# A change to a kernel

A Trainium2 kernel in raw Bass. Each change is traced through the code before it is run; then its result is given, and at the end why.

## The inputs

From the reference program:

~~~python
D_MODEL = 2048
BATCH = 1
SEQ = 512
DEPTH = 1
N_META = 16
CHUNK = 64
META_PAD = CHUNK - N_META
MLSTM_HEADS = 8
QK_HEAD_DIM = D_MODEL // 16
V_HEAD_DIM = D_MODEL // 8
D_QK = MLSTM_HEADS * QK_HEAD_DIM
D_V = MLSTM_HEADS * V_HEAD_DIM
D_CONV = D_MODEL
CONV_WIDTH = 31
PEER_HEADS = 8
PEER_KEYS = 128
PEER_EXPERTS = PEER_KEYS * PEER_KEYS
PEER_TOPK = 16
PEER_QDIM = 256
PEER_HALF = PEER_QDIM // 2
PEER_BLOCK = 128
FORGET_BIAS = 3.0
LOG_ZERO_GATE = -1.0e4
EPS = 1e-6
SEG_SIZES = (D_QK, D_QK, D_V, D_V, MLSTM_HEADS, MLSTM_HEADS, MLSTM_HEADS, MLSTM_HEADS, 2 * D_CONV, 2 * D_MODEL)
SPLIT_POINTS = tuple(sum(SEG_SIZES[:i + 1]) for i in range(len(SEG_SIZES) - 1))
D_IN_TOTAL = sum(SEG_SIZES)
kernel_name = 'hybrid_mlstm_conformer_peer_encoder'
_drawn_inputs = setup_inputs
def setup_inputs(seed: int = 0) -> dict:
    key = jax.random.key(seed)
    ks = jax.random.split(key, 20)
    def nrm(kk, shape, scale):
        return jax.random.normal(kk, shape, jnp.float32) * scale
    f_f0 = SPLIT_POINTS[4]
    f_b0 = SPLIT_POINTS[6]
    b_in = nrm(ks[4], (DEPTH, D_IN_TOTAL), 0.02)
    b_in = b_in.at[:, f_f0:f_f0 + MLSTM_HEADS].add(FORGET_BIAS).at[:, f_b0:f_b0 + MLSTM_HEADS].add(FORGET_BIAS)
    return {
        'x': nrm(ks[0], (BATCH, SEQ, D_MODEL), 1.0),
        'meta_tokens': nrm(ks[1], (N_META, D_MODEL), 1.0),
        'norm1_w': 1.0 + nrm(ks[2], (DEPTH, D_MODEL), 0.02),
        'w_in': nrm(ks[3], (DEPTH, D_MODEL, D_IN_TOTAL), D_MODEL ** -0.5),
        'b_in': b_in,
        'mlstm_norm_w': 1.0 + nrm(ks[5], (DEPTH, D_V), 0.02),
        'w_mlstm_out': nrm(ks[6], (DEPTH, D_V, D_MODEL), D_V ** -0.5),
        'conv_w': nrm(ks[7], (DEPTH, CONV_WIDTH, D_CONV), CONV_WIDTH ** -0.5),
        'conv_b': nrm(ks[8], (DEPTH, D_CONV), 0.02),
        'conv_ln_w': 1.0 + nrm(ks[9], (DEPTH, D_CONV), 0.02),
        'conv_ln_b': nrm(ks[10], (DEPTH, D_CONV), 0.02),
        'w_conv_out': nrm(ks[11], (DEPTH, D_CONV, D_MODEL), D_CONV ** -0.5),
        'b_conv_out': nrm(ks[12], (DEPTH, D_MODEL), 0.02),
        'w_o': nrm(ks[13], (DEPTH, D_MODEL, D_MODEL), D_MODEL ** -0.5),
        'norm2_w': 1.0 + nrm(ks[14], (DEPTH, D_MODEL), 0.02),
        'peer_w_q': nrm(ks[15], (DEPTH, D_MODEL, PEER_HEADS * PEER_QDIM), D_MODEL ** -0.5),
        'peer_sub_keys': nrm(ks[16], (DEPTH, 2, PEER_KEYS, PEER_HALF), PEER_HALF ** -0.5),
        'peer_u': nrm(ks[17], (DEPTH, PEER_EXPERTS, D_MODEL), D_MODEL ** -0.5),
        'peer_v': nrm(ks[18], (DEPTH, PEER_EXPERTS, D_MODEL), 0.5),
        'final_norm_w': 1.0 + nrm(ks[19], (D_MODEL,), 0.02),
    }
def setup_inputs(seed=0):
    import zlib
    import numpy as np
    out = dict(_drawn_inputs(seed))
    spreads = {}
    factors = {}
    for name, (base, spread) in spreads.items():
        noise = np.random.default_rng([zlib.crc32(name.encode()), seed]).standard_normal(out[name].shape)
        drawn = base * np.exp(spread * noise) if base else spread * noise
        out[name] = jnp.asarray(drawn.astype(out[name].dtype))
    for name, factor in factors.items():
        out[name] = (out[name] * factor).astype(out[name].dtype)
    return out
~~~

## The kernel

This version passes the check below. Parts that the changes do not touch are left out, as marked.

~~~python
from contextlib import ExitStack
import numpy as np
import concourse.bass as bass
from concourse import mybir
F32 = mybir.dt.float32
F32R = mybir.dt.float32r
U32 = mybir.dt.uint32
ALU = mybir.AluOpType
ACT = mybir.ActivationFunctionType
AX = mybir.AxisListType
ds = bass.ds
P = 128
D = 2048
KT = D // P
NM = 16
T = 512
L = T + NM
HALF = L // 2
TT = T // P
NH = 8
CW = 31
KEYS = 128
# ... lines 23 to 27 left out
NB_A1, NB_A2, NB_16, NB_E = 6 * NH, 4 * KT, 16, 128
A1, A2 = 0, NB_A1
B1 = A2 + NB_A2
B2 = B1 + NB_16
C1 = B2 + NB_16
# ... lines 33 to 49 stand in the diff
P_W = 1280
OUT_V = 11
OUT_SQUARES = [[], [], [], [0, 1, 2, 3], [4, 5, 6, 7], [8, 9], [10, 11], [12, 13]]
OUT_ORDER = [0, 1, 11, 2, 3, 12, 4, 5, 13, 6, 7, 14, 8, 9, 15, 10]
def encoder_block(nc, xT, w_proj, w_gate, b_gate, w_mo, w_co, w_o, w_q, u_blocks, v_blocks, cols,
# ... lines 55 to 58 left out
    h_dram = nc.dram_tensor("h_scratch", (P, KT * T), F32, kind="Internal").ap()
    z_dram = nc.dram_tensor("z_scratch", (NB_E, P, NT), F32, kind="Internal").ap()
    g_dram = nc.dram_tensor("g_scratch", (NT // CH, P, KEYS * CH), F32, kind="Internal").ap()
# ... lines 62 to 64 left out
    def place(name, shape, dt, offset=None):
        size = 4 * int(np.prod(shape[1:]))
        where = at[0] if offset is None else offset
        t = nc.alloc_sbuf_tensor_at(name, shape, dt, offset=where)
        if offset is None:
            at[0] += (size + 31) // 32 * 32
        return t
# ... lines 72 to 79 left out
    col = place("columns", [P, 9, KT], F32)
    N1W, N2W, FNW, MNW, CB, LNW, LNB, BCO, EPSC = range(9)
    bias = place("bias_proj", [P, NB_A1 + NB_A2], F32)
    nbias = place("neg_bias_o", [P, NB_A1], F32)
    cw_at = at[0]
    cw = place("conv_w", [P, KT * CW], F32)
    sk_at = at[0]
    sk = place("sub_keys", [P, 2, KEYS], F32)
    ones = place("ones", [P, P], F32)
    ident = place("ident", [P, P], F32)
    iota = place("iota", [P, P], F32)
    cT = place("c_cols", [P, 2, TT, NH], F32)
# ... lines 92 to 97 stand in the diff
    R2 = place("r2", [P, KT, T], F32)
    dd = at[0]
    assert nc.sbuf_usable_end - dd >= 35000, nc.sbuf_usable_end - dd
    def lay(start, items):
        made, where = [], start
        for name, shape, dt in items:
            made.append(place(name, shape, dt, where))
            where += (4 * int(np.prod(shape[1:])) + 31) // 32 * 32
        return made, where
# ... lines 107 to 128 left out
    row = 4 * T
    side, e6 = lay(e5, [(f"side{u}", [P, T], F32) for u in range(2)])
    assert e6 <= dd + 8 * row
    rsB = place("rstd_b", [P, T], F32, dd + 8 * row)
    SQ, e6 = lay(dd + 9 * row, [(f"square{u}", [P, T], F32) for u in range(4)])
    (tmpB, qry0, ssum), e6 = lay(e6, [(n, [P, T], F32) for n in ("tmp_b", "qry0", "square_sum")])
# ... lines 135 to 148 left out
    assert e8 <= dd, (e8, dd)
    (EQ, GA, EI), e9 = lay(dd + 2 * row, [("eq", [P, P * TOPK], F32), ("ga", [P, TT, PH * TOPK], F32), ("ei", [P, TT, P], F32)])
# ... lines 151 to 165 stand in the diff
    assert e12 <= dd
    GB, UG = [GB0, GB1], [UG0, UG1, UG2]
# ... lines 168 to 174 stand in the diff
    (XLO, VG2), e13 = lay(xl_at, [("x_lo_o", [P, KT, NT], F32R), ("v_row2", [P, D], F32)])
    assert e13 <= raw_at
# ... lines 177 to 179 left out
    GG, ZG, VG = [GG0, GG1], [ZG0, ZG1], [VG0, VG1, VG2]
    for end in (e, e4, e5, e6, e7, e9, e11, e14):
        assert end <= nc.sbuf_usable_end, (end - dd, nc.sbuf_usable_end - dd)
    with ExitStack() as ctx:
        bk = [ctx.enter_context(nc.psum_tensor(f"bank{i}", [P, 512], F32)) for i in range(8)]
        A = bk[3:]
        o_bank = [[bk[0], A[0]], [bk[2], bk[1]]]
        x_banks = [bk[2], A[0], A[3], A[4]]
        def sem(name):
            return ctx.enter_context(nc.semaphore(name))
# ... lines 190 to 196 left out
        x_lo = sem("x_lo_done")
        x_free = sem("x_tile_free")
        v_step = sem("v_step")
        turns = [sem("turns_v"), sem("turns_p"), sem("turns_t")]
        const_ld = sem("const_loaded")
        x_ld = [sem(f"x_loaded{i}") for i in range(4)]
        pool_const = sem("pool_const")
        sq_rdy = sem("square_ready")
        sq_pair = sem("squares_paired")
        ss_use = sem("square_used")
# ... lines 207 to 209 left out
        rt_rdy = sem("root_ready")
# ... lines 211 to 238 left out
        h_st, o_ld = sem("h_stored"), sem("h_reloaded")
        sc_rdy, sc_use = sem("scores_ready"), sem("scores_used")
# ... lines 241 to 246 stand in the diff
        hot_rdy = sem("one_hots_ready")
        g_mm = sem("g_ready")
        g_ev = sem("g_copied")
        g_add = sem("g_added")
        g_st = [sem("g_stored0"), sem("g_stored1")]
# ... lines 252 to 257 left out
        ix_rdy = sem("pair_indices_ready")
# ... lines 259 to 261 left out
        xr_w, xr_rdy, xr_ev = sem("x_weighted"), sem("x_turned"), sem("x_rows_ready")
        ug_ld = [sem(f"u_row_loaded{s}") for s in range(VSLOT)]
        ug_dot = sem("u_row_dotted")
        zp_act = sem("z_pairs_act")
        vg_ld = [sem(f"v_row_loaded{s}") for s in range(VSLOT)]
        vg_use = sem("v_row_added")
        hg_ld = sem("h_rows_loaded")
        at_rdy, at_add = sem("v_sums_turned"), sem("v_sums_added")
        v_root = sem("final_root_ready")
        tq_rdy, tq_sum = sem("v_token_squares"), sem("v_token_squares_added")
        ts_rdy, ts_root = sem("v_token_sum_ready"), sem("v_token_root_ready")
        tr_root, tail_rdy = sem("v_token_rstd_ready"), sem("v_token_out_ready")
        out_weighted = sem("out_weighted")
# ... lines 275 to 286 stand in the diff
            eng.dma_start(GG[par][:, :, :], g_dram[:, :, ds(g * (GJ * CH), GJ * CH)].rearrange("c p n -> p c n")
# ... lines 288 to 291 left out
        def _(sp):
# ... lines 293 to 381 left out
            def z_load(n):
                for u in range(2):
                    sp.wait_ge(w_lo, Z1 + u + 1 + n)
                    sp.dma_start(RAW[u][:, :], u_blocks[ds(n + u, 1), :, :].rearrange("o p n -> (o p) n")
# ... lines 386 to 410 stand in the diff
                    sp.wait_ge(w_lo, n + (O1 + 1))
                    sp.dma_start(RAW[r % 2][:, :], v_blocks[ds(n, 1), :, :].rearrange("o p n -> (o p) n")
                                 ).then_inc(w_loaded[r % 2], 16)
                    if more and r == 3:
                        sp.wait_ge(x_lo, 16 * gg + (8 * par + 88))
                        group_load(sp, 2 * gg + (par + 2), par, zg_ld, gg_ld)
            with sp.Fori(0, 7) as gg:
                for par in range(2):
                    out_blocks(gg, par, True)
# ... lines 420 to 429 stand in the diff
            for s in range(2):
                sp.wait_ge(z_st[s], 16 * NB_E // 2)
        @block.gpsimd
        def _(pool):
            pool.memset(ones[:], 1.0).then_inc(pool_const, 1)
            pool.memset(ident[:], 0.0).then_inc(pool_const, 1)
            pool.wait_ge(pool_const, 2)
            pool.affine_select(out=ident[:], in_=ident[:], compare_op=ALU.not_equal, fill=1.0, base=0,
# ... lines 438 to 443 stand in the diff
            pool.wait_ge(gv, 7)
# ... lines 445 to 559 left out
            with pool.Fori(0, PH) as i:
                pool.wait_ge(keys_top, 2 * i + 2)
                pool.sem_inc(turns[1], 1)
                for t in range(TT):
                    pool.tensor_tensor(CD[:, t, :].rearrange("p (a b) -> p a b", a=TOPK),
                                       SV0[:, t, :].unsqueeze(2).to_broadcast((P, TOPK, TOPK)),
                                       SV1[:, t, :].unsqueeze(1).to_broadcast((P, TOPK, TOPK)), ALU.add).then_inc(cand_rdy, 1)
            def z_store(n):
                for u in range(2):
                    pool.wait_ge(evac_a, n + (112 + u + 1))
                    pool.dma_start(z_dram[ds(n + u, 1), :, :].rearrange("o p t -> (o p) t"), zs[u][:, :]
# ... lines 571 to 613 stand in the diff
                pool.wait_ge(tq_rdy, q + 1)
                pool.sem_inc(turns[1], 1)
                if q == 0:
                    pool.tensor_copy(msum[:, :], SQ[0][:, :]).then_inc(tq_sum, 1)
                else:
                    pool.wait_ge(tq_sum, q)
                    pool.tensor_tensor(msum[:, :], msum[:, :], SQ[q][:, :], ALU.add).then_inc(tq_sum, 1)
            pool.wait_ge(sq_zero, 3)
            for k in range(KT - 2):
# ... lines 623 to 633 stand in the diff
                pe.matmul(dst, whi, xhi, start=start, stop=False)
# ... lines 635 to 794 left out
            def zone(n, u, free=False):
                blk(Z1 + n, u, [(bk[u], 0, NT)], [[(z_out, n - 1)]], free=free)
# ... lines 797 to 799 left out
            with pe.Fori(1, 3) as i:
                for u in range(2):
                    zone(2 * i + u, u)
# ... lines 803 to 816 stand in the diff
                m.then_inc(tr_rdy, 1)
            pe.sem_inc(g_mm, 2)
            with pe.Fori(0, Z_GATE // 2) as i:
                for u in range(2):
                    zone(2 * i + (Z_LOOK + u), u)
                    for g in range(2):
                        pe.wait_ge(hot_rdy, 4 * i + 2 * u + g + 1)
                        pe.wait_ge(g_ev, 4 * i + 2 * u + g + 1)
# ... lines 825 to 835 left out
            def out_block(n, u, par):
                pe.wait_ge(w_lo, n + (O1 + 3))
                pe.wait_ge(evac_v, 2 * n + (120 - 2))
                for k in range(2):
                    if (u, k) == (1, 1):
                        pe.wait_ge(z_out, NB_E)
                    for jj in range(GJ):
                        wcol = slice(jj * 256 + k * P, jj * 256 + k * P + P)
                        m = mm3(o_bank[u][k][:, 0:NT], WH[u][:, wcol], WL[u][:, wcol],
                                XHO[:, GJ * par + jj, :], XLO[:, GJ * par + jj, :], jj == 0, jj == GJ - 1)
                m.then_inc(w_used, 1)
            def out_group(gg, par):
                pe.wait_ge(x_lo, 80 + 8 * par + 8 + 16 * gg)
                pe.sem_inc(turns[2], 1)
# ... lines 850 to 856 stand in the diff
            pe.wait_ge(x_lo, 80 + KEYS)
# ... lines 858 to 864 stand in the diff
                        m.then_inc(at_rdy, 1)
                if r == 4:
                    pe.wait_ge(at_add, 4)
                    pe.wait_ge(tq_sum, 4)
                    for c in range(4):
# ... lines 870 to 879 stand in the diff
            def hi(n_slot, b, s):
                act.wait_ge(w_loaded[s], n_slot)
                act.wait_ge(w_used, b + 1)
                act.activation(WH[s][:, :], RAW[s][:, :], ACT.Copy).then_inc(w_hi, 1)
# ... lines 884 to 1076 left out
            act.activation(rsB[:, :], A[0][:, :], ACT.Sqrt, bias=col[:, EPSC, 0:1], scale=1.0 / D).then_inc(rt_rdy, 1)
            with act.Fori(0, 4) as i:
                follow(Q1, 2 * i)
# ... lines 1080 to 1087 stand in the diff
                hi2(Z1, n - u, u)
                act.wait_ge(z_out, n + 1)
                act.activation(zs[u][:, :], zs[u][:, :], ACT.Gelu_apprx_tanh).then_inc(evac_a, 1)
# ... lines 1091 to 1094 left out
            act.activation(GA[:, :, :], GA[:, :, :], ACT.Exp).then_inc(sm_exp, 1)
            gelu(3, 1)
# ... lines 1097 to 1127 stand in the diff
            gelu(NB_E - 2, 0)
            def act_hi(par, jj, cnt, sem_, free):
                act.wait_ge(act_rdy, cnt)
                act.wait_ge(sem_, free)
                act.activation(XHO[:, GJ * par + jj, :], ZG[par][:, jj, :], ACT.Copy).then_inc(x_hi, 1)
# ... lines 1133 to 1135 left out
            def out_square(k):
                act.wait_ge(evac_v, 120 + 2 * NB_E - KT + k + 1)
# ... lines 1138 to 1144 stand in the diff
                    act.activation(SQ[q][:, :].rearrange("p (k t) -> p k t", k=4), HG[:, 4 * q:4 * q + 4, :], ACT.Square
                                   ).then_inc(tq_rdy, 1)
            def ogroup(gg, par, more, tail):
                for r in range(8):
# ... lines 1149 to 1157 left out
                    if tail and r == 0:
                        act.wait_ge(x_lo, 80 + 8 * 15)
                    if tail and r == 2:
# ... lines 1161 to 1167 stand in the diff
                ogroup(gg, 1, True, False)
            ogroup(7, 0, True, False)
            ogroup(7, 1, False, True)
# ... lines 1171 to 1177 stand in the diff
        @block.vector
        def _(dve):
# ... lines 1180 to 1187 left out
            def link(ins):
                dve.wait_ge(v_step, step(ins))
# ... lines 1190 to 1558 left out
            def z_scale(n, u, stored):
                dve.wait_ge(w_used, n + (Z1 + 3))
                if stored is not None:
                    dve.wait_ge(z_st[u], stored)
                dve.tensor_tensor(zs[u][:, :], bk[u][:, 0:NT], rsB[:, 0:NT], ALU.mult).then_inc(z_out, 1)
                lo(n + (Z1 + 2), u)
# ... lines 1565 to 1596 left out
            def lookup(t):
                li, lj = look(t, TA, 0, EI), look(t, TB, 1, EJ)
                for u in range(3):
# ... lines 1600 to 1611 stand in the diff
            for part in look(TT - 1, TB, 1, EJ):
                link(part)
# ... lines 1614 to 1669 stand in the diff
                    dve.wait_ge(gg_first[par], 16)
# ... lines 1671 to 1674 left out
                dve.tensor_tensor(z3, z3, GG[par][:, :, jj * CH:jj * CH + CH], ALU.mult).then_inc(act_rdy, 1)
# ... lines 1676 to 1685 left out
            dve.wait_ge(o_ld, 16)
# ... lines 1687 to 1701 stand in the diff
                    n = 8 * g + r
# ... lines 1703 to 1715 stand in the diff
                        dve.wait_ge(hg_ld, 16)
                        for q in range(4):
                            dve.wait_ge(at_rdy, q + 1)
                            g4 = HG[:, 4 * q:4 * q + 4, :]
# ... lines 1720 to 1737 stand in the diff
    import concourse.bacc as bacc
# ... lines 1739 to 1788 left out
~~~

## The check

Each version is built for the chip and then run in the instruction-level simulator with its race detector on. The run must end, and the outputs must be finite and agree with the reference within bounds. A version can fail by a data race, a semaphore race, a deadlock, NaN or inf, wrong values, a read of memory that it has not written, or a refusal by the build. The simulator fills memory that was never written with NaN and refuses most reads of bytes that still belong to an earlier tile.

## Change 1, to the kernel above

~~~diff
--- before.py
+++ after.py
@@ -33,17 +33,23 @@
 Q1 = C1 + NB_16
 Z1 = Q1 + NB_16
 O1 = Z1 + NB_E
-Z_LOOK, Z_GATE, TOK = 16, 48, 8
+Z_LOOK, Z_GATE, TOK = 16, 44, 8
 CH = 32
 GJ = 8
 TG = TT - 1
-NT = TG * P
+N3 = TG * P
+NX = 32
+XG = P // NX
+XP = P // XG
+NT = N3 - NX
+PAIRS = XP + P
 VSLOT = 3
-V_FIRST, V_LAST = 1, 119
+X_FIRST, X_LAST, V_FIRST, V_LAST = 1, 24, 26, 119
+X_FLUSH = 25
 QD = P // 32
 U_A1, U_A2, U_B2, U_C1 = 0, 38, 99, 114
 U_A1_X, U_A2_X, U_B2_X, U_C1_X = 6, 52, B2 + 4, C1 + 4
-D_GATE, D_LATE = 9, 9
+D_GATE, D_LAST = 64, NB_E - 3
 NEXT_TILES = [[0, 1], [2], [3], [4], [5], [6], [7], []]
 F_OFF = [0, 512, 896, 1152]
 B_OFF = [0, 128, 384, 768]
@@ -92,6 +98,8 @@
     cM = place("c_meta", [NM, NH], F32)
     warm = place("table_warm_up", [P, 1], F32)
     rcol = place("rstd_column", [P, 1], F32)
+    rcol_x = place("rstd_column_x", [P, 1], F32)
+    sel = place("pick_token", [P, NX], F32)
     r1 = at[0]
     R1 = place("r1", [P, KT, L], F32)
     r2 = at[0]
@@ -151,15 +159,21 @@
     assert e9 <= dd + 8 * row
     (ixu, ixs, ixf, ixz), e9 = lay(dd + 2 * row, [("ix_j", [P, P], U32), ("ix_group", [P, P], U32), ("ix_row", [P, P], F32),
         ("ix_z", [P, P], F32)])
-    (VI, ZI, GS), e9 = lay(cw_at, [("v_index", [P, P], U32), ("z_index", [P, P], U32), ("gate_pairs", [P, P], F32)])
+    (VI, ZI, GS, VIX, ZIX, GSX), e9 = lay(cw_at, [("v_index", [P, P], U32), ("z_index", [P, P], U32), ("gate_pairs", [P, P], F32),
+        ("v_index_x", [P, XP], U32), ("z_index_x", [P, XP], U32), ("gate_pairs_x", [P, XP], F32)])
     assert e9 <= sk_at
-    ZP = place("z_pairs", [P, P], F32, sk_at)
+    (ZP, ZPX), e9 = lay(sk_at, [("z_pairs", [P, P], F32), ("z_pairs_x", [P, XP], F32)])
+    assert e9 <= sk_at + 8 * KEYS
     (EJ, smx), e9 = lay(dd + 9 * row, [("ej", [P, TT, P], F32), ("smx", [P, TT * PH], F32)])
     zs, e10 = lay(dd, [(f"z_stage{u}", [P, NT], F32) for u in range(2)])
+    (ZIT, VIT), e10 = lay(e10, [("z_index_tile", [P, P], U32), ("v_index_tile", [P, P], U32)])
+    assert e10 <= dd + 2 * row
     (IT, JT, AT), e10 = lay(dd + 2 * row, [(n, [P, NT], F32) for n in ("i_t", "j_t", "a_t")])
     assert e10 <= dd + 8 * row
     hot, e11 = lay(dd + 9 * row, [(f"{n}{s}", [P, 4, P], F32) for s in range(2) for n in ("hot_i", "hot_j")])
     hot_i, hot_j = hot[0::2], hot[1::2]
+    (XRX, rsX), e11 = lay(e11, [("x_rows_x", [P, QD, KT, 32], F32), ("rstd_x", [P, P], F32)])
+    X_AT = lambda k: k % 8 * T + k // 8 * P
     (GB0, UG0, XR), e12 = lay(r1, [("g_chunk0", [P, KEYS * CH], F32), ("u_row0", [P, D], F32), ("x_rows", [P, QD, KT, 32], F32)])
     assert e12 <= r2
     (GB1, UG1, UG2), e12 = lay(r2, [("g_chunk1", [P, KEYS * CH], F32), ("u_row1", [P, D], F32), ("u_row2", [P, D], F32)])
@@ -168,7 +182,7 @@
     (GG0, GG1, VG0), e13 = lay(r1, [(f"g_group{s}", [P, NT // CH, GJ * CH], F32) for s in range(2)] + [("v_row0", [P, D], F32)])
     assert e13 <= r2
     HG = place("h_rows", [P, KT, P], F32, r1 + 8 * GJ * NT)
-    (OUT, ACC), e13 = lay(r2, [("out_sums", [P, KT, NT], F32), ("v_sums", [P, D], F32)])
+    (OUT, ACC), e13 = lay(r2, [("out_sums", [P, KT, N3], F32), ("v_sums", [P, D], F32)])
     assert e13 <= dd
     (XHO, VG1), e13 = lay(xh_at, [("x_hi_o", [P, KT, NT], F32R), ("v_row1", [P, D], F32)])
     assert e13 <= xl_at
@@ -241,6 +255,9 @@
         keys_top, cand_rdy = sem("top_keys_ready"), sem("candidates_ready")
         sm_rdy, sm_exp = sem("softmax_in"), sem("softmax_exp")
         rt_done = sem("routing_done")
+        xi_rdy, xi_ld = sem("x_indices_ready"), sem("x_indices_loaded")
+        hot_i_rdy = sem("one_hots_i_ready")
+        ax_rdy, ax_add, sel_rdy = sem("x_sums_turned"), sem("x_sums_added"), sem("pick_token_ready")
         tr_rdy, tr_ev, tr_ah = sem("tables_turned"), sem("tables_ready"), sem("a_hi_ready")
         z_out = sem("z_scaled")
         z_st = [sem("z_stored0"), sem("z_stored1")]
@@ -275,12 +292,12 @@
         out_rdy, out_rdy_p, out_st = sem("out_ready"), sem("out_ready_pool"), sem("out_stored")
         block = ctx.enter_context(nc.Block())
         def dots(n):
-            if n < Z_LOOK + Z_GATE:
-                q, r = divmod(n - Z_LOOK, 8)
-                return [D_GATE * q + r] + ([D_GATE * q + 8] if r == 7 else [])
-            q, r = divmod(n - Z_LOOK - Z_GATE, 6)
-            p0 = D_GATE * Z_GATE // 8 + D_LATE * q
-            return [p for p in range(p0 + 3 * r // 2, p0 + 3 * (r + 1) // 2) if p < P]
+            g = Z_LOOK + Z_GATE
+            upto = lambda m: (D_GATE * (m - Z_LOOK) // Z_GATE if m <= g else
+                              min(PAIRS, D_GATE + (PAIRS - D_GATE) * (m - g) // (D_LAST + 1 - g)))
+            return range(upto(n), upto(n + 1))
+        def v_uses(p):
+            return p + 1 if p < XP else p + 2
         r1f = R1[:, :, :].rearrange("p k t -> p (k t)")
         def group_load(eng, g, par, z_ld, g_ld):
             eng.dma_start(ZG[par][:, :, :], z_dram[ds(g * GJ, GJ), :, 0:NT].rearrange("j p t -> p j t")).then_inc(z_ld[par], 16)
@@ -386,25 +403,28 @@
                                  ).then_inc(w_loaded[u], 16)
             with sp.Fori(0, (Z_LOOK + 4) // 2) as i:
                 z_load(2 * i)
+            def g_chunk(cc, half):
+                for m in range(2):
+                    z_load(Z_LOOK + 4 + 8 * cc + 4 * half + 2 * m)
+                sp.wait_ge(g_ev, 16 * cc + 8 * half + (8 + 4))
+                sp.dma_start(g_dram[ds(2 * cc + half, 1), :, :].rearrange("o p n -> (o p) n"), GB[half][:, :]
+                             ).then_inc(g_st[half], 16)
             with sp.Fori(0, NT // CH // 2) as cc:
                 for half in range(2):
-                    for m in range(2):
-                        z_load(Z_LOOK + 4 + 8 * cc + 4 * half + 2 * m)
-                    sp.wait_ge(g_ev, 16 * cc + 8 * half + (8 + 4))
-                    sp.dma_start(g_dram[ds(2 * cc + half, 1), :, :].rearrange("o p n -> (o p) n"), GB[half][:, :]
-                                 ).then_inc(g_st[half], 16)
-            with sp.Fori(0, 26) as i:
+                    g_chunk(cc, half)
+            g_chunk(NT // CH // 2, 0)
+            with sp.Fori(0, 28) as i:
                 z_load(Z_LOOK + 4 + Z_GATE + 2 * i)
             for s in range(2):
-                sp.wait_ge(g_st[s], 8 * (NT // CH) + 16)
+                sp.wait_ge(g_st[s], 16 * ((NT // CH + 1 - s) // 2) + 16)
                 sp.wait_ge(z_st[s], 8 * 16)
-            sp.wait_ge(ug_dot, P)
+            sp.wait_ge(ug_dot, PAIRS)
             group_load(sp, 1, 1, zg_first, gg_first)
             sp.wait_ge(h_st, 16)
             h3 = h_dram.rearrange("p (k t) -> p k t", k=KT)
-            sp.dma_start(OUT[:, :, :], h3[:, :, 0:NT]).then_inc(o_ld, 16)
+            sp.dma_start(OUT[:, :, :], h3[:, :, 0:N3]).then_inc(o_ld, 16)
             with sp.Fori(0, 4) as i:
-                z_load(Z_LOOK + 4 + Z_GATE + 52 + 2 * i)
+                z_load(Z_LOOK + 4 + Z_GATE + 56 + 2 * i)
             def out_blocks(gg, par, more):
                 for r in range(8):
                     n = 16 * gg + (8 * par + r)
@@ -420,10 +440,10 @@
             for par in range(2):
                 out_blocks(7, par, False)
             sp.wait_ge(tail_rdy, KT)
-            sp.dma_start(out[:, :, NT:T], HG[:, :, :]).then_inc(out_st, 16)
+            sp.dma_start(out[:, :, N3:T], HG[:, :, :]).then_inc(out_st, 16)
             for k in OUT_ORDER:
                 sp.wait_ge(*((out_rdy, k + 1) if k < OUT_V else (out_rdy_p, k - OUT_V + 1)))
-                sp.dma_start(out[:, k, 0:NT], OUT[:, k, :]).then_inc(out_st, 16)
+                sp.dma_start(out[:, k, 0:N3], OUT[:, k, :]).then_inc(out_st, 16)
             sp.wait_ge(out_st, 16 * KT + 16)
             sp.wait_ge(st_out, 16 * 2 * KT)
             sp.wait_ge(r_st, 64)
@@ -438,6 +458,11 @@
                                pattern=[[-1, P]], channel_multiplier=1).then_inc(pool_const, 1)
             pool.iota(iota[:], pattern=[[1, P]], base=0, channel_multiplier=0,
                       allow_small_or_imprecise_dtypes=True).then_inc(pool_const, 1)
+            pool.wait_ge(pool_const, 3)
+            pool.tensor_tensor(sel[:], ident[:, 0:NX], ident[:, NX:2 * NX], ALU.add).then_inc(sel_rdy, 1)
+            for g in range(2, XG):
+                pool.wait_ge(sel_rdy, g - 1)
+                pool.tensor_tensor(sel[:], sel[:], ident[:, NX * g:NX * g + NX], ALU.add).then_inc(sel_rdy, 1)
             pool.wait_ge(g_row, 2)
             for r, dst in enumerate((gi[:, 0, :], gf[:, 0, :], gi[:, 1, :], gf[:, 1, :])):
                 pool.dma_start(dst, gsb[8 * r:8 * r + 8, :]).then_inc(g_split, 16)
@@ -571,43 +596,56 @@
                                    ).then_inc(z_st[u], 16)
             def u_row(p):
                 pool.indirect_dma_start(UG[p % VSLOT][:, :], None, u_rows.rearrange("j r b a n -> (j r b) (a n)"),
-                                        bass.IndirectOffsetOnAxis(ap=ZI[:, p:p + 1], axis=0)).then_inc(ug_ld[p % VSLOT], 16)
+                                        bass.IndirectOffsetOnAxis(ap=ZIX[:, p:p + 1] if p < XP else ZI[:, p - XP:p - XP + 1], axis=0)
+                                        ).then_inc(ug_ld[p % VSLOT], 16)
             def z_stores(n):
                 pool.wait_ge(evac_a, n + 113)
                 pool.dma_start(z_dram[n, :, :], zs[n % 2][:, :]).then_inc(z_st[n % 2], 16)
-            with pool.Fori(0, Z_LOOK // 2) as i:
+            with pool.Fori(0, 7) as i:
                 z_store(2 * i)
-            pool.wait_ge(ix_rdy, 3)
+            pool.wait_ge(xi_rdy, 2)
+            for g in range(XG):
+                to, at_ = slice(NX * g, NX * g + NX), slice(XP * g, XP * g + XP)
+                pool.dma_start(ZIX[to, :], ZIT[P - NX:P, at_]).then_inc(xi_ld, 16)
+                pool.dma_start(VIX[to, :], VIT[P - NX:P, at_]).then_inc(xi_ld, 16)
+                pool.dma_start(GSX[to, :], GA[P - NX:P, TG - 1, at_]).then_inc(xi_ld, 16)
+            pool.wait_ge(xi_ld, 48 * XG)
             for b in range(QD):
                 pool.wait_ge(ur_st[b], 16 * KEYS)
+            pool.wait_ge(xr_rdy, 8)
+            u_row(0)
+            z_store(Z_LOOK - 2)
+            pool.wait_ge(ix_rdy, 3)
             pool.wait_ge(tr_rdy, 3)
-            for p in range(VSLOT):
+            for p in range(1, VSLOT):
                 u_row(p)
             for n in range(Z_LOOK, NB_E):
                 z_stores(n)
                 for p in dots(n):
-                    if p + VSLOT < P:
+                    if p + VSLOT < PAIRS:
                         pool.wait_ge(ug_dot, p + 1)
                         u_row(p + VSLOT)
                 if n == Z_LOOK + Z_GATE + 1:
                     for s in range(2):
-                        pool.wait_ge(g_st[s], 8 * (NT // CH) + 16)
+                        pool.wait_ge(g_st[s], 16 * ((NT // CH + 1 - s) // 2) + 16)
                         pool.wait_ge(z_st[s], 8 * (Z_LOOK + Z_GATE))
+                    pool.wait_ge(ug_dot, XP)
                     group_load(pool, 0, 0, zg_first, gg_first)
             def v_row(p):
                 pool.indirect_dma_start(VG[p % VSLOT][:, :], None, v_rows.rearrange("g i j d c -> (g i j) (d c)"),
-                                        bass.IndirectOffsetOnAxis(ap=VI[:, p:p + 1], axis=0)).then_inc(vg_ld[p % VSLOT], 16)
+                                        bass.IndirectOffsetOnAxis(ap=VIX[:, p:p + 1] if p < XP else VI[:, p - XP:p - XP + 1], axis=0)
+                                        ).then_inc(vg_ld[p % VSLOT], 16)
             pool.wait_ge(vr_st, 16 * NB_E)
-            pool.wait_ge(ug_dot, P)
+            pool.wait_ge(ug_dot, PAIRS)
             v_row(0)
             pool.wait_ge(w_used, O1 + 2)
             for p in range(1, VSLOT):
                 v_row(p)
-            for p in range(VSLOT, P):
-                pool.wait_ge(vg_use, p - VSLOT + 2)
+            for p in range(VSLOT, PAIRS):
+                pool.wait_ge(vg_use, v_uses(p - VSLOT) + 1)
                 v_row(p)
-            pool.wait_ge(vg_use, P)
-            pool.dma_start(HG[:, :, :], h_dram.rearrange("p (k t) -> p k t", k=KT)[:, :, NT:T]).then_inc(hg_ld, 16)
+            pool.wait_ge(vg_use, v_uses(PAIRS))
+            pool.dma_start(HG[:, :, :], h_dram.rearrange("p (k t) -> p k t", k=KT)[:, :, N3:T]).then_inc(hg_ld, 16)
             pool.wait_ge(x_lo, 80 + 8 * 15)
             pool.memset(ssum[:, :], 0.0).then_inc(sq_zero, 1)
             for q in range(4):
@@ -623,11 +661,11 @@
                 pool.wait_ge(sq_rdy, 3 * KT + k + 1)
                 pool.wait_ge(ss_use, 3 * KT + k - 1)
                 pool.sem_inc(turns[1], 1)
-                pool.tensor_tensor(ssum[:, 0:NT], ssum[:, 0:NT], SQ[k % 4][:, 0:NT], ALU.add).then_inc(ss_use, 1)
+                pool.tensor_tensor(ssum[:, 0:N3], ssum[:, 0:N3], SQ[k % 4][:, 0:N3], ALU.add).then_inc(ss_use, 1)
             pool.wait_ge(v_root, 1)
             for k in range(OUT_V, KT):
                 pool.wait_ge(out_weighted, k - OUT_V + 1)
-                pool.tensor_tensor(OUT[:, k, :], OUT[:, k, :], rsB[:, 0:NT], ALU.mult).then_inc(out_rdy_p, 1)
+                pool.tensor_tensor(OUT[:, k, :], OUT[:, k, :], rsB[:, 0:N3], ALU.mult).then_inc(out_rdy_p, 1)
         @block.tensor
         def _(pe):
             def mm3(dst, whi, wlo, xhi, xlo, start, stop):
@@ -803,14 +841,24 @@
             pe.wait_ge(xr_w, KT)
             for q, bank in enumerate(x_banks):
                 for k in range(4):
-                    m = pe.transpose(bank[:, P * k:P * k + P], r1f[:, (4 * q + k) * T + NT:(4 * q + k) * T + T], ident[:])
+                    m = pe.transpose(bank[:, P * k:P * k + P], r1f[:, (4 * q + k) * T + N3:(4 * q + k) * T + T], ident[:])
                 m.then_inc(xr_rdy, 1)
-            with pe.Fori(3, Z_LOOK // 2) as i:
+            with pe.Fori(3, 6) as i:
+                for u in range(2):
+                    zone(2 * i + u, u)
+            pe.wait_ge(xr_w, 2 * KT)
+            pe.wait_ge(xr_ev, 4)
+            for q, bank in enumerate(x_banks):
+                for k in range(4):
+                    m = pe.transpose(bank[:, P * k:P * k + P], r1f[:, X_AT(4 * q + k):X_AT(4 * q + k) + P], ident[:])
+                m.then_inc(xr_rdy, 1)
+            with pe.Fori(6, Z_LOOK // 2) as i:
                 for u in range(2):
                     zone(2 * i + u, u)
             pe.wait_ge(rt_done, 1)
-            pe.wait_ge(xr_ev, 4)
-            pe.transpose(A[0][:, NT:T], rsB[:, NT:T], ident[:])
+            pe.wait_ge(xr_ev, 8)
+            pe.transpose(A[0][:, N3:T], rsB[:, N3:T], ident[:])
+            pe.transpose(A[1][:, N3:T], rsX[:, :], ident[:])
             for k, src in enumerate((EI, EJ, GA)):
                 for t in range(TG):
                     m = pe.transpose(A[k][:, P * t:P * t + P], src[:, t, :], ident[:])
@@ -850,7 +898,24 @@
                 with pe.Fori(0, 4) as m_:
                     for u in range(2):
                         out_block(16 * gg + 8 * par + 2 * m_ + u, u, par)
-            with pe.Fori(0, KEYS // GJ // 2 - 1) as gg:
+            def x_flush():
+                pe.wait_ge(vg_use, v_uses(XP - 1) + 1)
+                pe.wait_ge(sel_rdy, XG - 1)
+                for k in range(KT):
+                    m = pe.matmul(A[1][:, NX * k:NX * k + NX], ACC[:, P * k:P * k + P], sel[:], start=k == 0, stop=k == KT - 1,
+                                  skip_group_check=True)
+                m.then_inc(ax_rdy, 1)
+            for g in range(4):
+                if g < X_FLUSH // 8:
+                    out_group(g // 2, g % 2)
+                else:
+                    pe.wait_ge(x_lo, 80 + 8 * g + 8)
+                    pe.sem_inc(turns[2], 1)
+                    for r in range(8):
+                        out_block(8 * g + r, r % 2, g % 2)
+                        if 8 * g + r == X_FLUSH:
+                            x_flush()
+            with pe.Fori(2, KEYS // GJ // 2 - 1) as gg:
                 for par in range(2):
                     out_group(gg, par)
             out_group(7, 0)
@@ -858,7 +923,8 @@
             for r in range(8):
                 out_block(120 + r, r % 2, 1)
                 if r == 1:
-                    pe.wait_ge(vg_use, P + 1)
+                    pe.wait_ge(vg_use, v_uses(PAIRS))
+                    pe.wait_ge(ax_add, 1)
                     for q in range(4):
                         for k in range(4):
                             m = pe.transpose(A[1 + q][:, P * k:P * k + P], ACC[:, (4 * q + k) * P:(4 * q + k) * P + P], ident[:])
@@ -870,10 +936,10 @@
                         m = pe.matmul(A[4][:, 0:P], ones[:], msum[:, P * c:P * c + P], start=c == 0, stop=c == 3)
                     m.then_inc(ts_rdy, 1)
             pe.wait_ge(ss_use, 4 * KT - 3)
-            pe.matmul(A[1][:, 0:NT], ones[:], ssum[:, 0:NT], start=True, stop=False)
+            pe.matmul(A[1][:, 0:N3], ones[:], ssum[:, 0:N3], start=True, stop=False)
             for k in range(KT - 2, KT):
                 pe.wait_ge(sq_rdy, 3 * KT + k + 1)
-                m = pe.matmul(A[1][:, 0:NT], ones[:], SQ[k % 4][:, 0:NT], start=False, stop=k == KT - 1)
+                m = pe.matmul(A[1][:, 0:N3], ones[:], SQ[k % 4][:, 0:N3], start=False, stop=k == KT - 1)
             m.then_inc(ss_spread, 1)
         @block.scalar
         def _(act):
@@ -1080,8 +1146,12 @@
             act.wait_ge(h_st, 16)
             act.wait_ge(x_lo, 80)
             for k in range(KT):
-                xk = r1f[:, k * T + NT:k * T + T]
+                xk = r1f[:, k * T + N3:k * T + T]
                 act.activation(xk, xk, ACT.Identity, scale=col[:, N2W, k:k + 1]).then_inc(xr_w, 1)
+            for k in range(KT):
+                act.activation(r1f[:, X_AT(k):X_AT(k) + P].rearrange("p (g t) -> p g t", t=NX),
+                               r1f[:, k * T + NT:k * T + N3].unsqueeze(1).to_broadcast((P, XG, NX)), ACT.Identity,
+                               scale=col[:, N2W, k:k + 1]).then_inc(xr_w, 1)
             with act.Fori(4, 8) as i:
                 follow(Q1, 2 * i)
             def gelu(n, u):
@@ -1097,31 +1167,41 @@
             with act.Fori(2, 4) as i:
                 for u in range(2):
                     gelu(2 * i + u, u)
-            for q, bank in enumerate(x_banks):
-                act.wait_ge(xr_rdy, 4)
-                act.activation(XR[:, :, 4 * q:4 * q + 4, :].rearrange("p a k c -> p k a c"),
-                               bank[:, :].rearrange("p (k a c) -> p k a c", k=4, a=QD), ACT.Copy).then_inc(xr_ev, 1)
-            with act.Fori(4, Z_LOOK // 2) as i:
+            def take_x(dst, n):
+                act.wait_ge(xr_rdy, n)
+                for q, bank in enumerate(x_banks):
+                    act.activation(dst[:, :, 4 * q:4 * q + 4, :].rearrange("p a k c -> p k a c"),
+                                   bank[:, :].rearrange("p (k a c) -> p k a c", k=4, a=QD), ACT.Copy).then_inc(xr_ev, 1)
+            take_x(XR, 4)
+            with act.Fori(4, 6) as i:
+                for u in range(2):
+                    gelu(2 * i + u, u)
+            take_x(XRX, 8)
+            with act.Fori(6, Z_LOOK // 2) as i:
                 for u in range(2):
                     gelu(2 * i + u, u)
             act.wait_ge(tr_rdy, 3)
             act.activation(AT[:, :], A[2][:, 0:NT], ACT.Copy).then_inc(tr_ah, 1)
             act.sem_inc(g_ev, 4)
+            def g_chunk(cc, half):
+                for b in range(4):
+                    gelu(8 * cc + (Z_LOOK + 4 * half + b), b % 2)
+                    for g in range(2):
+                        act.wait_ge(g_mm, 16 * cc + (8 * half + 2 * b + g + 3))
+                        act.wait_ge(g_st[half], 16 * cc + 16)
+                        dst = GB[half][:, :].rearrange("p (j t) -> p t j", t=CH)
+                        act.activation(dst[:, TOK * b + 4 * g:TOK * b + 4 * g + 4, :],
+                                       A[2 * (b % 2) + g][:, :].rearrange("p (t j) -> p t j", t=4), ACT.Copy).then_inc(g_ev, 1)
             with act.Fori(0, NT // CH // 2) as cc:
                 for half in range(2):
-                    for b in range(4):
-                        gelu(8 * cc + (Z_LOOK + 4 * half + b), b % 2)
-                        for g in range(2):
-                            act.wait_ge(g_mm, 16 * cc + (8 * half + 2 * b + g + 3))
-                            act.wait_ge(g_st[half], 16 * cc + 16)
-                            dst = GB[half][:, :].rearrange("p (j t) -> p t j", t=CH)
-                            act.activation(dst[:, TOK * b + 4 * g:TOK * b + 4 * g + 4, :],
-                                           A[2 * (b % 2) + g][:, :].rearrange("p (t j) -> p t j", t=4), ACT.Copy).then_inc(g_ev, 1)
+                    g_chunk(cc, half)
+            g_chunk(NT // CH // 2, 0)
             with act.Fori((Z_LOOK + Z_GATE) // 2, NB_E // 2 - 4) as i:
                 for u in range(2):
                     gelu(2 * i + u, u)
-            act.wait_ge(ug_dot, P)
+            act.wait_ge(ug_dot, PAIRS)
             act.activation(ZP[:, :], ZP[:, :], ACT.Gelu_apprx_tanh, scale=rcol[:, 0:1]).then_inc(zp_act, 1)
+            act.activation(ZPX[:, :], ZPX[:, :], ACT.Gelu_apprx_tanh, scale=rcol_x[:, 0:1]).then_inc(zp_act, 1)
             with act.Fori(NB_E // 2 - 4, NB_E // 2 - 1) as i:
                 for u in range(2):
                     gelu(2 * i + u, u)
@@ -1138,7 +1218,7 @@
                 act.wait_ge(tq_sum, 4)
                 if k >= 4:
                     act.wait_ge(ss_use, 3 * KT + k - 4)
-                act.activation(SQ[k % 4][:, 0:NT], OUT[:, k, :], ACT.Square).then_inc(sq_rdy, 1)
+                act.activation(SQ[k % 4][:, 0:N3], OUT[:, k, :], ACT.Square).then_inc(sq_rdy, 1)
             def token_squares():
                 for q in range(4):
                     act.wait_ge(at_add, q + 1)
@@ -1161,7 +1241,7 @@
                         token_squares()
                     if tail and r == 6:
                         act.wait_ge(ts_rdy, 1)
-                        act.activation(rsB[:, NT:T], A[4][:, 0:P], ACT.Sqrt, bias=col[:, EPSC, 0:1], scale=1.0 / D
+                        act.activation(rsB[:, N3:T], A[4][:, 0:P], ACT.Sqrt, bias=col[:, EPSC, 0:1], scale=1.0 / D
                                        ).then_inc(ts_root, 1)
             with act.Fori(0, 7) as gg:
                 ogroup(gg, 0, True, False)
@@ -1171,7 +1251,7 @@
             out_square(KT - 2)
             out_square(KT - 1)
             act.wait_ge(ss_spread, 3)
-            act.activation(rsB[:, 0:NT], A[1][:, 0:NT], ACT.Sqrt, bias=col[:, EPSC, 0:1], scale=1.0 / D).then_inc(rt_rdy, 1)
+            act.activation(rsB[:, 0:N3], A[1][:, 0:N3], ACT.Sqrt, bias=col[:, EPSC, 0:1], scale=1.0 / D).then_inc(rt_rdy, 1)
             act.wait_ge(sq_rdy, 4 * KT)
             for k in range(OUT_V, KT):
                 act.activation(OUT[:, k, :], OUT[:, k, :], ACT.Identity, scale=col[:, FNW, k:k + 1]).then_inc(out_weighted, 1)
@@ -1600,12 +1680,30 @@
                     for part in range(2):
                         link(next(li) if 2 * u + part < 3 else next(lj))
                     z_scale(4 * t + (u + 3), (u + 1) % 2, 32 * t + (16 + (u + 1) // 2 * 16))
+            def indices(t, zi, vi, ready):
+                ei, ej = EI[:, t, :], EJ[:, t, :]
+                link(dve.tensor_copy(ixu[:, :], ej))
+                link(dve.tensor_scalar(ixs[:, :], ixu[:, :], 3, None, ALU.logical_shift_right))
+                link(dve.tensor_copy(ixf[:, :], ixs[:, :]))
+                link(dve.tensor_scalar(ixz[:, :], ei, float(QD), None, ALU.mult))
+                link(dve.scalar_tensor_tensor(ixz[:, :], ej, float(P), ixz[:, :], ALU.mult, ALU.add))
+                link(dve.scalar_tensor_tensor(ixf[:, :], ixf[:, :], float(P * GJ - GJ), ej, ALU.mult, ALU.add))
+                link(dve.scalar_tensor_tensor(ixf[:, :], ei, float(GJ), ixf[:, :], ALU.mult, ALU.add))
+                link(dve.tensor_copy(ixu[:, :], ei))
+                link(dve.tensor_scalar(ixs[:, :], ixu[:, :], 5, None, ALU.logical_shift_right))
+                link(dve.scalar_tensor_tensor(ixz[:, :], ixs[:, :], 1.0 - 32 * QD, ixz[:, :], ALU.mult, ALU.add))
+                dve.tensor_copy(zi[:, :], ixz[:, :]).then_inc(ready, 1)
+                dve.tensor_copy(vi[:, :], ixf[:, :]).then_inc(ready, 1)
+                dve.wait_ge(ready, 2)
             with dve.Fori(0, TT - 2) as t:
                 loop(t, 6)
                 lookup(t)
                 z_scale(4 * t + 6, 0, 32 * t + 48)
                 done(TT - 2)
             lookup(TT - 2)
+            link(dve.tensor_copy(rsX[:, :].rearrange("p (g t) -> p g t", t=NX),
+                                 rsB[:, NT:N3].unsqueeze(1).to_broadcast((P, XG, NX))))
+            indices(TG - 1, ZIT, VIT, xi_rdy)
             for part in look(TT - 1, TA, 0, EI):
                 link(part)
             z_scale(Z_LOOK - 2, 0, 8 * Z_LOOK - 16)
@@ -1614,56 +1712,38 @@
             dve.wait_ge(v_step, here())
             dve.sem_inc(rt_done, 1)
             z_scale(Z_LOOK - 1, 1, 8 * Z_LOOK - 16)
-            ei, ej = EI[:, TG, :], EJ[:, TG, :]
-            link(dve.tensor_copy(ixu[:, :], ej))
-            link(dve.tensor_scalar(ixs[:, :], ixu[:, :], 3, None, ALU.logical_shift_right))
-            link(dve.tensor_copy(ixf[:, :], ixs[:, :]))
-            link(dve.tensor_scalar(ixz[:, :], ei, float(QD), None, ALU.mult))
-            link(dve.scalar_tensor_tensor(ixz[:, :], ej, float(P), ixz[:, :], ALU.mult, ALU.add))
-            link(dve.scalar_tensor_tensor(ixf[:, :], ixf[:, :], float(P * GJ - GJ), ej, ALU.mult, ALU.add))
-            link(dve.scalar_tensor_tensor(ixf[:, :], ei, float(GJ), ixf[:, :], ALU.mult, ALU.add))
-            link(dve.tensor_copy(ixu[:, :], ei))
-            link(dve.tensor_scalar(ixs[:, :], ixu[:, :], 5, None, ALU.logical_shift_right))
-            link(dve.scalar_tensor_tensor(ixz[:, :], ixs[:, :], 1.0 - 32 * QD, ixz[:, :], ALU.mult, ALU.add))
-            dve.tensor_copy(ZI[:, :], ixz[:, :]).then_inc(ix_rdy, 1)
-            dve.tensor_copy(VI[:, :], ixf[:, :]).then_inc(ix_rdy, 1)
+            indices(TG, ZI, VI, ix_rdy)
             dve.tensor_copy(GS[:, :], GA[:, TG, :]).then_inc(ix_rdy, 1)
             dve.wait_ge(ix_rdy, 3)
             dve.wait_ge(tr_rdy, 3)
             dve.tensor_copy(IT[:, :], A[0][:, 0:NT]).then_inc(tr_ev, 1)
-            dve.tensor_copy(rcol[:, :], A[0][:, NT:NT + 1]).then_inc(tr_ev, 1)
+            dve.tensor_copy(rcol[:, :], A[0][:, N3:N3 + 1]).then_inc(tr_ev, 1)
+            dve.tensor_copy(rcol_x[:, :], A[1][:, N3:N3 + 1]).then_inc(tr_ev, 1)
             dve.tensor_copy(JT[:, :], A[1][:, 0:NT]).then_inc(tr_ev, 1)
             dve.wait_ge(tr_ah, 1)
-            dve.wait_ge(tr_ev, 3)
-            def dot(p, s, n):
-                dve.wait_ge(ug_ld[s], 16 * n)
-                dve.scalar_tensor_tensor(UG[s][:, :], UG[s][:, :], 1.0, XR[:, :, :, :].rearrange("p a k c -> p (a k c)"),
-                                         ALU.mult, ALU.mult, accum_out=ZP[:, ds(p, 1)]).then_inc(ug_dot, 1)
-            with dve.Fori(0, NT // CH // 2) as cc:
-                for b in range(8):
-                    n = 8 * cc + b
-                    for g in range(2):
-                        dve.wait_ge(g_mm, 2 * n + (g + 1))
-                        dve.tensor_tensor(hot_i[g][:, :, :], iota[:, :].unsqueeze(1).to_broadcast((P, 4, P)),
-                                          IT[:, ds(TOK * n + 4 * g, 4)].unsqueeze(2).to_broadcast((P, 4, P)), ALU.is_equal)
-                        for q in range(4):
-                            tok = TOK * n + (4 * g + q)
-                            o = dve.tensor_scalar(hot_j[g][:, q, :], iota[:, :], JT[:, ds(tok, 1)], AT[:, ds(tok, 1)],
-                                                  ALU.is_equal, ALU.mult)
-                        o.then_inc(hot_rdy, 1)
-                    z_scale(n + Z_LOOK, b % 2, 8 * n + 8 * (Z_LOOK - b % 2))
-                    for r in dots(Z_LOOK + b):
-                        dot(D_GATE * cc + r, r % VSLOT, 3 * cc + (r // VSLOT + 1))
-            with dve.Fori(0, 8) as i:
-                for b in range(6):
-                    n = 6 * i + (Z_LOOK + Z_GATE + b)
-                    z_scale(n, b % 2, 8 * n - 8 * (b % 2))
-                    for r in dots(Z_LOOK + Z_GATE + b):
-                        dot(D_LATE * i + r, r % VSLOT, 3 * i + (r // VSLOT + 1))
-            for n in range(Z_LOOK + Z_GATE + 48, NB_E - 2):
+            dve.wait_ge(tr_ev, 4)
+            def dot(p):
+                s = p % VSLOT
+                x, z = (XRX, ZPX[:, p:p + 1]) if p < XP else (XR, ZP[:, p - XP:p - XP + 1])
+                dve.wait_ge(ug_ld[s], 16 * (p // VSLOT) + 16)
+                dve.scalar_tensor_tensor(UG[s][:, :], UG[s][:, :], 1.0, x[:, :, :, :].rearrange("p a k c -> p (a k c)"),
+                                         ALU.mult, ALU.mult, accum_out=z).then_inc(ug_dot, 1)
+            def hots(n):
+                for g in range(2):
+                    dve.wait_ge(g_mm, 2 * n + (g + 1))
+                    dve.tensor_tensor(hot_i[g][:, :, :], iota[:, :].unsqueeze(1).to_broadcast((P, 4, P)),
+                                      IT[:, TOK * n + 4 * g:TOK * n + 4 * g + 4].unsqueeze(2).to_broadcast((P, 4, P)), ALU.is_equal)
+                    for q in range(4):
+                        tok = TOK * n + 4 * g + q
+                        o = dve.tensor_scalar(hot_j[g][:, q, :], iota[:, :], JT[:, tok:tok + 1], AT[:, tok:tok + 1],
+                                              ALU.is_equal, ALU.mult)
+                    o.then_inc(hot_rdy, 1)
+            for n in range(Z_LOOK, NB_E - 2):
+                if n < Z_LOOK + Z_GATE:
+                    hots(n - Z_LOOK)
                 z_scale(n, n % 2, 8 * (n - n % 2))
-                for r in dots(n):
-                    dot(r, r % VSLOT, r // VSLOT + 1)
+                for p in dots(n):
+                    dot(p)
             def product(g, par, jj):
                 if g < 2:
                     dve.wait_ge(zg_first[par], 16)
@@ -1687,15 +1767,23 @@
             dve.memset(ACC[:, :], 0.0).then_inc(vg_use, 1)
             def v_add(p):
                 if p == 0:
-                    dve.wait_ge(zp_act, 1)
+                    dve.wait_ge(zp_act, 2)
                     link(dve.tensor_tensor(GS[:, :], GS[:, :], ZP[:, :], ALU.mult))
+                    link(dve.tensor_tensor(GSX[:, :], GSX[:, :], ZPX[:, :], ALU.mult))
+                gate = GSX[:, p:p + 1] if p < XP else GS[:, p - XP:p - XP + 1]
                 dve.wait_ge(vg_ld[p % VSLOT], 16 * (p // VSLOT) + 16)
-                dve.wait_ge(vg_use, p + 1)
-                dve.scalar_tensor_tensor(ACC[:, :], VG[p % VSLOT][:, :], GS[:, p:p + 1], ACC[:, :], ALU.mult, ALU.add
+                dve.wait_ge(vg_use, v_uses(p))
+                dve.scalar_tensor_tensor(ACC[:, :], VG[p % VSLOT][:, :], gate, ACC[:, :], ALU.mult, ALU.add
                                          ).then_inc(vg_use, 1)
             def v_due(n):
-                at_ = lambda m: min(max(m - V_FIRST, 0) * P // (V_LAST + 1 - V_FIRST), P)
-                return range(at_(n), at_(n + 1))
+                part = lambda m, first, last, k: min(max(m - first, 0) * k // (last + 1 - first), k)
+                upto = lambda m: part(m, X_FIRST, X_LAST, XP) + part(m, V_FIRST, V_LAST, P)
+                return range(upto(n), upto(n + 1))
+            def x_flushed():
+                dve.wait_ge(ax_rdy, 1)
+                dve.memset(ACC[:, :], 0.0).then_inc(vg_use, 1)
+                o = OUT[:, :, NT:N3]
+                dve.tensor_tensor(o, A[1][:, :].rearrange("p (k t) -> p k t", k=KT), o, ALU.add).then_inc(ax_add, 1)
             for g in range(KEYS // GJ):
                 par, more, tail = g % 2, g < KEYS // GJ - 1, g == KEYS // GJ - 1
                 for r in range(8):
@@ -1703,13 +1791,15 @@
                     dve.wait_ge(w_used, n + (O1 + 3))
                     dve.wait_ge(evac_v, 2 * n + (120 - KT + 2))
                     for k in range(2):
-                        o = OUT[:, 2 * r + k, :]
+                        o = OUT[:, 2 * r + k, 0:NT]
                         dve.tensor_tensor(o, o_bank[r % 2][k][:, 0:NT], o, ALU.add).then_inc(evac_v, 1)
                     if not (tail and r >= 6):
                         lo(O1 + n + 2, r % 2)
                     for jj in NEXT_TILES[r] if more else []:
                         product(g + 1, 1 - par, jj)
                         product_lo(1 - par, jj, 8 * g + 88)
+                    if n == X_FLUSH:
+                        x_flushed()
                     for p in v_due(n):
                         v_add(p)
                     if tail and r == 1:
@@ -1720,18 +1810,18 @@
                             dve.tensor_tensor(g4, A[1 + q][:, :].rearrange("p (k t) -> p k t", k=4), g4, ALU.add).then_inc(at_add, 1)
                     if tail and r == 6:
                         dve.wait_ge(ts_root, 1)
-                        dve.reciprocal(rsB[:, NT:T], rsB[:, NT:T]).then_inc(tr_root, 1)
+                        dve.reciprocal(rsB[:, N3:T], rsB[:, N3:T]).then_inc(tr_root, 1)
                         dve.wait_ge(tr_root, 1)
                         dve.wait_ge(at_add, 4)
                         for k in range(KT):
-                            dve.scalar_tensor_tensor(HG[:, k, :], HG[:, k, :], col[:, FNW, k:k + 1], rsB[:, NT:T],
+                            dve.scalar_tensor_tensor(HG[:, k, :], HG[:, k, :], col[:, FNW, k:k + 1], rsB[:, N3:T],
                                                      ALU.mult, ALU.mult).then_inc(tail_rdy, 1)
             dve.wait_ge(rt_rdy, 5)
-            dve.reciprocal(rsB[:, 0:NT], rsB[:, 0:NT]).then_inc(v_root, 1)
+            dve.reciprocal(rsB[:, 0:N3], rsB[:, 0:N3]).then_inc(v_root, 1)
             dve.wait_ge(v_root, 1)
             dve.wait_ge(evac_v, 120 + 2 * NB_E)
             for k in range(OUT_V):
-                dve.scalar_tensor_tensor(OUT[:, k, :], OUT[:, k, :], col[:, FNW, k:k + 1], rsB[:, 0:NT], ALU.mult, ALU.mult
+                dve.scalar_tensor_tensor(OUT[:, k, :], OUT[:, k, :], col[:, FNW, k:k + 1], rsB[:, 0:N3], ALU.mult, ALU.mult
                                          ).then_inc(out_rdy, 1)
 def kernel(x, meta_tokens, norm1_w, w_in, b_in, mlstm_norm_w, w_mlstm_out, conv_w, conv_b, conv_ln_w, conv_ln_b,
            w_conv_out, b_conv_out, w_o, norm2_w, peer_w_q, peer_sub_keys, peer_u, peer_v, final_norm_w):
~~~

### Trace

1. The hunks, in order.
- Constants: `Z_GATE` 44, `N3` = 384, `NX` = 32, `XG` = 4, `XP` = 32, `NT` = 352, `PAIRS` = 160, `D_GATE` = 64, `D_LAST` = 125, plus the `X_*`/`V_*` schedule.
- New tiles: `rcol_x`, `sel`, `VIX`, `ZIX`, `GSX`, `ZPX`, `ZIT`, `VIT`, `XRX`, `rsX`. `OUT` is N3 wide.
- Semaphores `xi_*`, `ax_*`, `sel_rdy`; new `dots` and `v_uses`.
- SP: the g store loop becomes 11 chunks; the `z_load` loops are 10, 22, 28 and 4 trips; the wait becomes `ug_dot` of `PAIRS`; output uses N3.
- Pool: `sel`, index DMAs, 160 u rows and 160 v rows.
- PE: a second set of row transposes, the `rsX` transpose, `x_flush` into `A[1]`.
- ACT: repeated columns, `take_x`, 11 g chunks, a second gelu.
- DVE: `indices` twice, unrolled `dot`/`hots`, `x_flushed`, a two-phase `v_due`.

2. Space in reused areas. At `cw_at`: 3*512 + 3*128 = 1920 against 16*31*4 = 1984, fits. At `sk_at`: 640 against 1024. `zs` ends at dd+2816, and `ZIT` and `VIT` end at dd+3840, below dd+4096. `IT`, `JT`, `AT` take 4224 bytes, and the `ix*` tiles take 2048 from the same start, so `AT` at +2816 does not touch them. The hot tiles end at dd+13*2048, `XRX` at dd+34816, `rsX` at dd+35328. The printed assert guarantees only 35000 bytes, while the loop over ends checks `e11`. The placements before `dd` are partly left out, so this total cannot be formed. It remains a possible refusal.

3. Are the groups and g chunks complete? 352/32 = 11 chunks; `GG` is 11*256*4 = 11264 bytes each, two make 22528 = 8*GJ*NT, so `HG` lands exactly on `VG0`, and its DMA waits for `v_uses(PAIRS)`. Chunks with half 0: six, so `g_st[0]` = 96+16 = 112 = 16*(12//2)+16. Half 1: five, 96 = 16*(11//2)+16. Both waits match; this closes.

4. Repeated x columns. `X_AT(k)` lies in flat rows 0..7, columns 0..255. The sources are columns 352..383 of each row, so nothing overlaps inside one activation. `XR` covers rows 12..15 and is written later on ACT, after `gelu(7)`, which waits for `z_out`. `UG0` covers rows 8..11, and `u_row(0)` waits `pool.wait_ge(xr_rdy, 8)`, which follows `pe.wait_ge(xr_w, 2 * KT)`. `GB0` covers rows 0..7 and is filled only after the tables are turned. Bank reuse: the second transposes wait `xr_ev` 4, and the table transposes wait `xr_ev` 8. Closed. Whether `XRX` overlies a routing table still in use depends on left-out lines.

5. Index DMAs. `indices(TG - 1, ZIT, VIT, xi_rdy)` ends with `dve.wait_ge(ready, 2)`; Pool waits 2, issues 12 DMAs, and waits 48*4 = 192. Partition 32g+t receives token 352+t, picks 32g..32g+31. Could the wait before `z_store(14)` lock? DVE's `lookup(2)` scales up to block 13 and needs stores only through block 11, which Pool has already handled. `z_scale(14)` asks `z_st[0]` for 112, seven stores, blocks 0..12; Pool did these too. PE reaches `xr_rdy` 8 after zone 11, and ACT supplies `xr_ev` 4 after gelu 7. No cycle here.

6. U-block loads on SP. First loop: blocks 0..19. Chunks: 20 + 8cc + 4half + 2m, the last (cc=5, half=0) loads 60..63. `sp.Fori(0, 28)` starts at 16+4+44 = 64; trip 27 loads 118 and 119. After these come `sp.wait_ge(ug_dot, PAIRS)`, the group load, the OUT load, and only then four trips from 64+56 = 120: blocks 120..127. The coverage is complete, but blocks 120..127 lie behind `ug_dot` >= 160.

7. When does `ug_dot` reach 160? In `dots`, g = 60. For m > 60, upto(m) = min(160, 64 + 96*(m-60)//66).
- m = 61: 64+1 = 65.
- m = 90: 64 + 2880//66 = 64+43 = 107.
- m = 118: 64 + 5568//66 = 64+84 = 148.
- m = 120: 64 + 5760//66 = 64+87 = 151.
- m = 125: 64 + 6240//66 = 64+94 = 158.
- m = 126: 64+96 = 160.

So the final pairs, 158 and 159, belong to n = 125. DVE issues `z_scale(n, ...)` before `for p in dots(n): dot(p)`.

8. Does the n = 125 work depend on loads held by SP? `z_scale(125)` has `dve.wait_ge(w_used, n + (Z1 + 3))`, so it wants block 125's matmuls finished. `zone` reads weights split from `RAW`, and `hi` waits `act.wait_ge(w_loaded[s], n_slot)` for them. The U blocks reach `RAW` only in `z_load`, and block 120 onward has not been issued. In fact DVE stops earlier: `z_scale(118)` ends in `lo(n + (Z1 + 2), u)`, the split of block 120. Even allowing that call to pass, only blocks up to 119 can be scaled, and upto(120) = 151 dots exist. 151 < 160.

9. Might the earlier numbers show the same shape while passing? The old schedule had 54 pairs at block 64 and 9 per 6 blocks after it. Pair 127 came at n = 64+48+1 = 113. `z_scale(113)` plus `lo` of 115 needs nothing past block 119, so the old wait for P was reachable. The new schedule moved the last pair from 113 to 125, while the SP wait stayed between blocks 119 and 120.

10. A second cycle. ACT runs `gelu` for blocks 60..119 and then `act.wait_ge(ug_dot, PAIRS)`. Its loop body carries `hi2(Z1, n - u, u)`, the high split for coming blocks, so high splits beyond about block 121 also sit behind 160 dots. Block 125's matmul needs one of them. Thus ACT alone would also hold DVE short of `z_scale(125)`. Pool cannot help: only `dot` increments `ug_dot`, and it is on DVE.

11. Remaining places. `v_uses` inserts one extra count for the second memset after the 32 x pairs; `x_flush` waits 1+32 = 33 = `v_uses(31)+1`. `x_flushed` clears `ACC` after `ax_rdy`, and PE's final turn waits `ax_add`. `sel` takes 3 increments; `sel_rdy` >= 3 matches. The flush matmuls use start only at k = 0, with disjoint columns of one bank; by the PSUM page of the Trainium skill, later ones find the bits clear and overwrite. These look consistent and come after the stop.

12. Weighing. The cycle holds on every schedule: SP waits for 160 dots; the last dots wait for block 125; block 125 waits for SP's load. Possible earlier failures are the unsummed space for `e11` and the unseen routing layout under `XRX`; neither is shown by printed lines. The forecast is a deadlock near block 118 of the U projection.

Verdict before the run: it deadlocks (chance of passing: 3 in 100).

### Result

The version deadlocked.

~~~text
DeadlockException: Deadlock detected!
simulate(): machine quiescent with 7 timeline(s) still parked — deadlock:
  Core 0: DVE waits for ACT, ACT waits for SP, SP waits for DVE.
  The program has branches, so an instruction said to be still to come may never run.
  Core 0: DVE is stuck at I-15612 (TensorTensor, kernel.py:1279): w_hi (Sem102) is 296 and must be >= 297. ACT I-11333 (Activation, kernel.py:949) adds 1 on each pass of its loop, and ACT is stuck in that loop at I-11331; 35 more instructions would add to it.
  Core 0: ACT is stuck at I-11331 (RegisterAlu, just before kernel.py:949): w_loaded0 (Sem100) is 2368 and must be >= 2384. SP I-1666 (DMACopy, kernel.py:402) would add 16, but comes 7 instructions after I-1646, where SP is stuck; 16 more instructions would add to it.
  Core 0: SP is stuck at I-1646 (DMACopy, kernel.py:303): u_row_dotted (Sem216) is 148 and must be >= 160. DVE I-15614 (TensorScalarPtr, kernel.py:1729) would add 1, but comes 1 instruction after I-15612, where DVE is stuck; 11 more instructions would add to it.
  Core 0: PE is stuck at I-8251 (RegisterAlu, just before kernel.py:672): w_lo (Sem103) is 298 and must be >= 299. DVE I-15612 (TensorTensor, kernel.py:1279) would add 1, but DVE is stuck at it; 135 more instructions would add to it.
  Core 0: PL is stuck at I-3208 (DMACopy, kernel.py:603): evac_a (Sem106) is 230 and must be >= 231. ACT I-11337 (Activation, kernel.py:1160) adds 1 on each pass of its loop, and ACT is stuck in that loop at I-11331; 5 more instructions would add to it.
~~~

## Trying a fix

Steps 7 to 10 found this. SP holds at `ug_dot` 148 of 160, ACT at `w_loaded0` 2368 of 2384 (block 120), DVE at `w_hi` 296 of 297 inside `z_scale(118)`. `D_LAST` must therefore be 117; moving SP's wait alone would leave ACT's.

~~~diff
--- before.py
+++ after.py
@@ -50,5 +50,5 @@
 U_A1, U_A2, U_B2, U_C1 = 0, 38, 99, 114
 U_A1_X, U_A2_X, U_B2_X, U_C1_X = 6, 52, B2 + 4, C1 + 4
-D_GATE, D_LAST = 64, NB_E - 3
+D_GATE, D_LAST = 64, NB_E - 11
 NEXT_TILES = [[0, 1], [2], [3], [4], [5], [6], [7], []]
 F_OFF = [0, 512, 896, 1152]
~~~

Now `upto(118)` is 64 + 96*58//58 = 160. The last dots follow `z_scale(117)`, which splits block 119, the last block loaded before SP's wait. ACT's wait after `gelu(119)` closes too. Pool and DVE read the same `dots`, so slots and counts stay matched, at most two pairs per block. The V phase was never reached: the flush counts 33, 34 and 162 recount correctly, but left-out layouts there may hide a race or wrong values. Chance of passing: 77 in 100.

The patched version passed the check.

The run confirms that moving the last dots earlier ends the circle under the check; the patched version was not run on a chip. The patch cures the fault. It gives up the spread of the last 96 pairs to block 125, packing them into 58 blocks, not 66. "`D_LAST` must therefore be 117" is too strong: with the waits in place 117 is the largest value. Moving SP's and ACT's waits later together is another place to mend, and how far ACT's may move rests on `hi2`, whose body is left out.

## Why change 1 failed

The rule comes from the code: a full count may be awaited only if its last increment needs nothing that is issued behind the wait, on any queue. Before the change the schedule of dots ended early enough for both SP's and ACT's waits, though no line tied the two together. A chip would hang too: the debugging page of the Trainium skill names unsatisfiable semaphore waits as a cause.

The trace in hindsight. The forecast was right. Steps 6 to 8 decided it, and they hold.

Step 10's second cycle does not show in the message and leans on `hi2`, whose body is left out. The patched version keeps ACT's wait in its place and passes, since the last dots now come before anything that ACT issues behind it. The build and the simulation settle step 2's doubt about `e11`. Step 4's doubt about what lies under `XRX` is settled for the check by the patched version, which keeps that placement. Step 11's flush also stands unchanged there.

To carry over. When work moves to later blocks and a wait for its count stays in place, find the block that supplies the last increment counted, and check that nothing it needs (here loads and splits, with their look-ahead of two) is issued behind such a wait on any queue.
